# Transformer block stack with gated feed-forward, several attention forms and retention

A Trainium2 kernel in Tile, and a series of changes to it. Each change is traced through the code, then its result is given.

`Stream` cuts all weights into 390 chunks of 128 by 1024 values: a DMA fills a `raw` tile (4 slots), ScalarE copies it as the high half of a `whl` tile (5 slots), and VectorE subtracts to get the low half. `lin` takes weight slices with `get` and sums three products per k-tile with `mm3` into a PSUM tile of `pp` (3 slots), which an `evac` function then takes. The residual stays in SBUF as `H`; `prep` scales it into `X`, split in two halves, and gathers the squares for the norms. `mixer` and `layer` run lists of attention units with further projections queued as `fillers`, and `swiglu` and `mlp` are the feed-forward parts. The framework orders engines by semaphores that it derives from the tile accesses, and frees a slot once every access to its tile is done.

## The inputs

The reference program's inputs, by name, type and shape:

~~~text
x: float32 [1, 256, 1024]
positions: int32 [1, 256]
norm_ffn1: float32 [1, 1024]
ffn1_gate: float32 [1, 1024, 2816]
ffn1_up: float32 [1, 1024, 2816]
ffn1_down: float32 [1, 2816, 1024]
norm_mix: float32 [1, 1024]
w_in: float32 [1, 1024, 3992]
cmp_pe_k: float32 [1, 32, 64]
cmp_k_w1: float32 [1, 2048, 256]
cmp_k_w2: float32 [1, 256, 64]
cmp_pe_v: float32 [1, 32, 64]
cmp_v_w1: float32 [1, 2048, 256]
cmp_v_w2: float32 [1, 256, 64]
swa_sinks: float32 [1, 8]
w_branch_a: float32 [1, 512, 1024]
w_branch_b: float32 [1, 512, 1024]
w_out: float32 [1, 1024, 1024]
norm_ffn2: float32 [1, 1024]
ffn2_gate: float32 [1, 1024, 2816]
ffn2_up: float32 [1, 1024, 2816]
ffn2_down: float32 [1, 2816, 1024]
norm_final: float32 [1024]
g_mix_2: float32 [2, 1024]
w_in_2: float32 [2, 1024, 2760]
g_q_2: float32 [2, 768]
w_uq_2: float32 [2, 768, 768]
g_kv_2: float32 [2, 256]
w_ukv_2: float32 [2, 256, 1024]
g_ret_2: float32 [2, 256]
w_out_2: float32 [2, 1024, 1024]
g_mlp_2: float32 [2, 1024]
w_ff1_2: float32 [2, 1024, 4096]
w_ff2_2: float32 [2, 4096, 1024]
g_final_2: float32 [1024]
~~~

## The kernel

This version passes the check below. Parts that the changes do not touch are left out, as marked.

~~~python
import math
from collections import deque
from contextlib import ExitStack
import numpy as np
import concourse.bass as bass
import concourse.tile as tile
from concourse import mybir
F32 = mybir.dt.float32
F32R = mybir.dt.float32r
I32 = mybir.dt.int32
AF = mybir.ActivationFunctionType
ALU = mybir.AluOpType
AX = mybir.AxisListType
P = 128
S = 256
D = 1024
KT = D // P
FF = 2816
FF2 = 4096
NEG = -1e30
CH = 1024
NCH = 390
LOOK = 3
NSLOT = 38
def _perm64():
    return np.concatenate([np.arange(0, 16), np.arange(32, 48), np.arange(16, 32), np.arange(48, 64)])
PERM = _perm64()
def _cols(parts):
    return np.concatenate([np.asarray(p) for p in parts])
def _heads(base, width, heads, perm=None):
    perm = np.arange(width) if perm is None else perm
    return _cols([base + h * width + perm for h in heads])
def _rope_consts(dim, perm):
# ... lines 34 to 41 left out
    return np.tile(c, (r, 1)).astype(np.float32), np.tile(s, (r, 1)).astype(np.float32)
def _constants():
# ... lines 44 to 47 left out
    d = np.tile(PERM, 2)
# ... lines 49 to 57 left out
    for t in range(2):
        tok = t * P + np.arange(P)[:, None]
        vis = ((b * 16 + 31)[None, :] <= tok) & (b < 15)[None, :]
        va.append(np.tile(np.where(vis, 0.0, NEG), (1, 2)))
        vm.append(np.tile(np.where(vis, 1.0, 0.0), (1, 2)))
# ... lines 63 to 69 left out
    c["bmv"] = bmv
    c["bd"] = np.where(g == (np.arange(P)[None, :] // 64), 1.0 / 64, 0.0)
    c["C64"], c["S64"] = _rope_consts(64, PERM)
    c["C32"], c["S32"] = _rope_consts(32, np.arange(32))
# ... lines 74 to 78 left out
CONST = _constants()
PARAMS = [
# ... lines 81 to 83 left out
EARLY = ["idf", "inv", "sgn"]
LATE = ["visa", "vism", "bmk", "bmv", "bd"]
LAYER = ["C64", "S64", "C32", "S32", "dec", "maskA", "maskC"]
# ... lines 87 to 103 left out
OFF, NEARLY, NLATE, NCST = _offsets()
_W1 = (512, 128, 128, 128, 128, 128, 128, 24, 512, 64, 64, 1024, 1024)
_N1 = ("nq", "kc", "vc", "ksl", "vsl", "kwn", "vwn", "ng", "sq", "sk", "sv", "ga", "gb")
O1 = dict(zip(_N1, np.concatenate([[0], np.cumsum(_W1)])[:-1].tolist()))
_W2 = (768, 256, 32, 256, 64, 64, 256, 32, 8, 256, 256, 256, 256)
_N2 = ("cq", "ckv", "kr", "aq", "ak", "av", "qi", "ki", "wi", "rq", "rk", "rv", "rg")
O2 = dict(zip(_N2, np.concatenate([[0], np.cumsum(_W2)])[:-1].tolist()))
class Stream:
    def __init__(self, nc, dram, raw, whl):
        self.nc, self.dram, self.raw, self.whl = nc, dram, raw, whl
        self.loaded, self.col, self.cur = 0, CH, -1
        self.tiles, self.specs = {}, []
    def pre(self, upto):
        nc = self.nc
        while self.loaded < min(upto, NCH):
            c = self.loaded
            r = self.raw.tile([P, CH], F32, name="raw", tag="raw")
            nc.sync.dma_start(r, self.dram[c])
            w = self.whl.tile([P, 2, CH], F32R, name="whl", tag="whl")
            nc.scalar.activation(w[:, 0, :], r, AF.Copy)
            nc.vector.tensor_tensor(out=w[:, 1, :], in0=r, in1=w[:, 0, :].bitcast(F32), op=ALU.subtract)
            self.tiles[c] = w
            self.loaded += 1
    def get(self, name, rows, cols):
        n = len(cols)
        if self.col + n > CH:
            self.cur += 1
            self.col = 0
            self.tiles.pop(self.cur - 1, None)
            self.pre(self.cur + 1 + LOOK)
        w, o = self.tiles[self.cur], self.col
        self.specs.append((self.cur, o, name, rows, cols))
        self.col += n
        return w[0 : len(rows), 0, o : o + n], w[0 : len(rows), 1, o : o + n]
class Net:
    def __init__(self, ctx, tc, w, cst, pos, xT, out, dbg=None):
        self.tc, self.nc = tc, tc.nc
        nc = self.nc
        E = ctx.enter_context
        self.cp = E(tc.tile_pool(name="cp", bufs=1))
        raw = E(tc.tile_pool(name="rawp", bufs=4))
        whl = E(tc.tile_pool(name="whlp", bufs=LOOK + 2))
        self.tp = E(tc.tile_pool(name="tp", bufs=2))
        self.sp = E(tc.tile_pool(name="sp", bufs=4))
        PS = bass.MemoryType.PSUM
        self.pp = E(tc.tile_pool(name="pp", bufs=3, space=PS))
        self.pss = E(tc.tile_pool(name="pss", bufs=2, space=PS))
        self.pst = E(tc.tile_pool(name="pst", bufs=1, space=PS))
        self.pso = E(tc.tile_pool(name="pso", bufs=2, space=PS))
        E(tc.manual_schedule())
        self.W = Stream(nc, w, raw, whl)
        self.cst_d, self.pos_d, self.out_d, self.xT_d = cst, pos, out, xT
        self.dbg = dbg
        self.fillers = deque()
        self.free = deque(range(NSLOT))
        self.owner = {}
        self.H = [self.cp.tile([P, S], F32, name=f"h{d}") for d in range(KT)]
        self.X = [self.cp.tile([P, 2, S], F32R, name=f"x{d}") for d in range(KT)]
        self.cst = self.cp.tile([P, NLATE], F32, name="cst")
    def c(self, name, rows=P):
        o, w = OFF[name]
        return self.cst[0:rows, o : o + w]
    def take(self, shape=(P, 2, S), dtype=F32R):
        i = self.free.popleft()
        t = self.cp.tile(list(shape), dtype, name="slot", tag=f"slot{i}")
        self.owner[id(t)] = (i, t)
        return t
    def give(self, *ts):
        for t in ts:
            self.free.append(self.owner.pop(id(t))[0])
    def values(self):
        t = self.take((P, 2, 192))
        self.nc.gpsimd.memset(t[:, :, 64:128].bitcast(F32), 0.0)
        return t
    def put_values(self, t, src):
        v = t.rearrange("p i (b c) -> p i b c", c=64)
        self.nc.scalar.activation(v[:, 0, 0::2, :], src, AF.Copy)
        self.nc.vector.tensor_tensor(out=v[:, 1, 0::2, :], in0=src, in1=v[:, 0, 0::2, :].bitcast(F32), op=ALU.subtract)
    def t256(self, name="t256"):
        return self.tp.tile([P, S], F32, name=name, tag="t256", bufs=8)
    def dump(self, name, ap):
        if self.dbg is not None and name in self.dbg:
            self.nc.sync.dma_start(self.dbg[name], ap if ap.dtype == F32 else ap.bitcast(F32))
    def split(self, dst, src, n=S):
        nc = self.nc
        nc.scalar.activation(dst[:, 0, :n], src, AF.Copy)
        nc.vector.tensor_tensor(out=dst[:, 1, :n], in0=src, in1=dst[:, 0, :n].bitcast(F32), op=ALU.subtract)
    def fill(self, ns):
        while ns > 0 and self.fillers:
            try:
                ns -= next(self.fillers[0])
            except StopIteration:
                self.fillers.popleft()
    def drain(self):
        while self.fillers:
            self.fill(1e9)
    def run(self, gen):
        for _ in gen:
            pass
    def mm3(self, o, ah, al, bh, bl, start, stop):
        mm = self.nc.tensor.matmul
        mm(o, lhsT=ah, rhs=bh, start=start, stop=False)
        mm(o, lhsT=ah, rhs=bl, start=False, stop=False)
        mm(o, lhsT=al, rhs=bh, start=False, stop=stop)
    def lin(self, name, rows, cols, xs, evac):
        p = self.pp.tile([P, 512], F32, name="p", tag="p")
        o = p[0 : len(cols), 0:S]
        n = len(rows)
        for k in range(n):
            wh, wl = self.W.get(name, rows[k], cols)
            x = xs[k]
            self.mm3(o, wh, wl, x[0 : len(rows[k]), 0, :], x[0 : len(rows[k]), 1, :], k == 0, k == n - 1)
            yield 321.0
        evac(o)
    def nat(self, name, rows, cols, xs, evac):
        ps = [self.pp.tile([P, 512], F32, name="p", tag="p") for _ in range(2)]
# ... lines 220 to 230 left out
    KROWS = [np.arange(k * P, k * P + P) for k in range(32)]
    def prep(self, d, gain, acc="ssum", sq_gain=None):
        nc, X, H = self.nc, self.X, self.H
        nc.vector.tensor_scalar(out=X[d][:, 0, :], in0=H[d], scalar1=gain[:, d : d + 1], scalar2=None, op0=ALU.mult)
        nc.vector.scalar_tensor_tensor(
            out=X[d][:, 1, :], in0=H[d], scalar=gain[:, d : d + 1], in1=X[d][:, 0, :].bitcast(F32),
            op0=ALU.mult, op1=ALU.subtract)
        self.sumsq(d, self.ss[0])
        if sq_gain is not None:
            self.sumsq(d, self.ss[1], sq_gain)
    def sumsq(self, d, s, sq_gain=None):
        nc = self.nc
        kw = {} if sq_gain is None else {"scale": sq_gain[:, d : d + 1]}
        if d == 0:
            nc.scalar.activation(s, self.H[d], AF.Square, **kw)
        else:
            q = self.t256("sq")
            nc.scalar.activation(q, self.H[d], AF.Square, **kw)
            nc.gpsimd.tensor_tensor(out=s, in0=s, in1=q, op=ALU.add)
    def colsum(self, s):
        p = self.pst.tile([P, 512], F32, name="t", tag="t")
        for t in range(2):
            self.nc.tensor.matmul(p[:, t : t + 1], lhsT=s[:, t * P : t * P + P], rhs=self.ones, start=True, stop=True)
        return p[:, 0:2]
    def rsqrt2(self, dst, p, inv_n, pre=None):
        nc = self.nc
        m = self.sp.tile([P, 2], F32, name="m2", tag="m2")
        src = p
        if pre is not None:
            u = self.sp.tile([P, 2], F32, name="u2", tag="u2")
            nc.vector.tensor_tensor(out=u, in0=p, in1=pre, op=ALU.mult)
            src = u
        nc.vector.tensor_scalar(out=m, in0=src, scalar1=inv_n, scalar2=1e-6, op0=ALU.mult, op1=ALU.add)
        nc.gpsimd.tensor_tensor(out=dst, in0=m, in1=self.mh, op=ALU.pow)
    def bcast(self, dst, rs):
        p = self.pst.tile([P, 512], F32, name="t", tag="t")
        for t in range(2):
            self.nc.tensor.matmul(
                p[:, t * P : t * P + P], lhsT=rs[:, t : t + 1].to_broadcast([P, P]), rhs=self.c("idf"),
                start=True, stop=True)
        self.nc.scalar.activation(dst, p[:, 0:S], AF.Copy)
    def norm1(self):
        self.rsqrt2(self.rs, self.colsum(self.ss[0]), 1.0 / D)
    def norm2(self):
        self.bcast(self.R, self.rs)
    def swiglu(self, pre, gain_next, **kw):
        nc = self.nc
        NT = FF // P
        F = []
        rows = self.KROWS[:KT]
        def act(pg, pu):
            a = self.t256("a")
            nc.vector.tensor_tensor(out=a, in0=pg, in1=self.R, op=ALU.mult)
            th = self.t256("th")
            nc.scalar.activation(th, a, AF.Tanh, scale=0.5)
            nc.vector.scalar_tensor_tensor(out=a, in0=th, scalar=1.0, in1=a, op0=ALU.add, op1=ALU.mult)
            nc.vector.tensor_tensor(out=th, in0=pu, in1=a, op=ALU.mult)
            f = self.take()
            self.split(f, th)
            F.append(f)
        got = []
        for ft in range(NT):
            cols = np.arange(ft * P, ft * P + P)
            self.run(self.lin(pre + "_gate", rows, cols, self.X, got.append))
            if ft == 0:
                self.norm1()
            self.run(self.lin(pre + "_up", rows, cols, self.X, got.append))
            if ft == 0:
                self.norm2()
            act(*got)
            got.clear()
        for d in range(KT):
            def evac(p, d=d):
                t = self.t256("dn")
                nc.vector.tensor_tensor(out=t, in0=p, in1=self.R, op=ALU.mult)
                nc.vector.scalar_tensor_tensor(
                    out=self.H[d], in0=t, scalar=0.25, in1=self.H[d], op0=ALU.mult, op1=ALU.add)
                self.prep(d, gain_next, **kw)
            self.run(self.lin(pre + "_down", self.KROWS[:NT], np.arange(d * P, d * P + P), F, evac))
        self.give(*F)
    def mlp(self, l, gain_next, last):
        nc = self.nc
        NT = FF2 // P
        F = []
        got = []
        def act(p):
            r = self.t256("r")
            nc.scalar.activation(r, p, AF.Relu)
            nc.vector.tensor_tensor(out=r, in0=r, in1=r, op=ALU.mult)
            f = self.take()
            self.split(f, r)
            F.append(f)
        for ft in range(NT):
            self.run(self.lin(f"w_ff1_{l}", self.KROWS[:KT], np.arange(ft * P, ft * P + P), self.X, act))
            if ft == 0:
                self.norm1()
# ... lines 327 to 330 left out
        for d in range(KT):
            def evac(p, d=d):
                t = self.t256("dn")
                nc.vector.tensor_tensor(out=t, in0=p, in1=R2, op=ALU.mult)
                nc.vector.tensor_tensor(out=self.H[d], in0=self.H[d], in1=t, op=ALU.add)
                if last:
                    self.sumsq(d, self.ss[0])
                else:
                    self.prep(d, gain_next)
            self.run(self.lin(f"w_ff2_{l}", self.KROWS[:NT], np.arange(d * P, d * P + P), F, evac))
        self.give(*F)
    SHUF = [i ^ 16 for i in range(32)]
    def rope(self, p, C, Sn, dst, rows=P):
        r = self.rope_f32(p, C, Sn, rows)
        self.split(dst[0:rows], r)
    def rope_f32(self, p, C, Sn, rows=P):
        nc = self.nc
        sh = self.t256("sh")[0:rows]
        nc.vector.stream_shuffle(sh, p, self.SHUF)
        t = self.t256("rt")[0:rows]
        nc.vector.tensor_tensor(out=t, in0=p, in1=C, op=ALU.mult)
        nc.vector.tensor_tensor(out=sh, in0=sh, in1=Sn, op=ALU.mult)
        nc.vector.tensor_tensor(out=t, in0=t, in1=sh, op=ALU.add)
        return t
    def tab(self, name):
        return self.cp.tile([P, S], F32, name=f"tab_{name}", tag=f"tab_{name}")
    def s_mm(self, u):
        nc = self.nc
        s = self.pss.tile([P, 512], F32, name="s", tag="s")
# ... lines 360 to 371 left out
    def softmax(self, u):
        nc = self.nc
        s = u["s"]
        if u["kind"] == "ret":
            t = self.tp.tile([P, 384], F32, name="P", tag="P", bufs=3)
# ... lines 377 to 379 left out
            pt = self.tp.tile([P, 2, 384], F32R, name="PT", tag="PT", bufs=2)
# ... lines 381 to 383 left out
        nm = self.sp.tile([P, 2], F32, name="nm", tag="nm")
        nc.vector.tensor_reduce(out=nm[:, 0:1], in_=s[:, 0:128], axis=AX.X, op=ALU.max, negate=True)
        nc.vector.tensor_reduce(out=nm[:, 1:2], in_=s[:, 128:384], axis=AX.X, op=ALU.max, negate=True)
        sm = self.sp.tile([P, 2], F32, name="sm", tag="sm")
        Pt = self.tp.tile([P, 384], F32, name="P", tag="P", bufs=3)
# ... lines 389 to 393 left out
        if h is not None:
            es = self.sp.tile([P, 2], F32, name="es", tag="es")
            nc.scalar.activation(es, nm, AF.Exp, bias=self.c("sink")[:, h : h + 1])
            nc.vector.tensor_tensor(out=sm, in0=sm, in1=es, op=ALU.add)
        ri = self.sp.tile([P, 2], F32, name="ri", tag="ri")
# ... lines 399 to 404 left out
    def transp(self, u):
        if u["kind"] == "ret":
            return
        t = self.pst.tile([P, 512], F32, name="t", tag="t")
        for b in range(3):
            self.nc.tensor.transpose(t[:, b * P : b * P + P], u["P"][:, b * P : b * P + P], self.c("idf"))
        pt = self.tp.tile([P, 2, 384], F32R, name="PT", tag="PT", bufs=2)
        self.split(pt, t[:, 0:384], 384)
        u["pt"] = pt
    def av(self, u):
        pair = u["pair"]
        if pair.get("o") is None:
            pair["o"] = self.pso.tile([P, 512], F32, name="o", tag="o")[:, 0:S]
# ... lines 418 to 427 left out
    def cmp_av(self, pair, pt, vbd):
        o = pair["o"]
        pair["n"] += 1
        last = pair["n"] == pair["total"]
        self.mm3(o, vbd[:, 0, :], vbd[:, 1, :], pt[:, 0, :], pt[:, 1, :], False, last)
        self.give(pt)
        if last:
            pair["done"](o)
    def out_hl(self, dst):
        def done(o):
            self.split(dst, o)
        return done
# ... lines 440 to 456 left out
    def start(self):
# ... lines 458 to 463 left out
        posi = self.tp.tile([P, S], I32, name="posi", tag="P", bufs=3)
        nc.gpsimd.dma_start(posi, self.pos_d)
        nc.gpsimd.dma_start(self.cst[:, NEARLY:], self.cst_d[:, NEARLY:NLATE])
        self.ones = cp.tile([P, 1], F32, name="ones")
        nc.vector.memset(self.ones, 1.0)
        self.mh = cp.tile([P, 2], F32, name="mh")
        nc.vector.memset(self.mh, -0.5)
        self.ss = [cp.tile([P, S], F32, name="ss0"), self.tab("sl0")]
        self.rs = cp.tile([P, 2], F32, name="rs")
        self.R = cp.tile([P, S], F32, name="R")
# ... lines 474 to 481 left out
        M = 1.5 * 2.0**23
# ... lines 483 to 499 left out
        self.idr = cp.tile([P, P], F32R, name="idr")
        nc.gpsimd.tensor_copy(self.idr, self.c("idf"))
        self.maskA, self.maskC = (cp.tile([P, 384], F32R, name=n) for n in ("maskA", "maskC"))
        for n, m in (("maskA", self.maskA), ("maskC", self.maskC)):
            f = self.tp.tile([P, 384], F32, name="maskf", tag="P", bufs=3)
# ... lines 505 to 507 left out
        self.visa = cp.tile([P, 64], F32R, name="visa")
        nc.gpsimd.tensor_copy(self.visa, self.c("visa"))
        self.nsink = cp.tile([P, 8], F32, name="nsink")
        nc.gpsimd.tensor_scalar(out=self.nsink, in0=self.c("sink"), scalar1=-1.0, scalar2=None, op0=ALU.mult)
    def compress(self, e, pe, dst):
        nc = self.nc
        xt = self.tp.tile([P, 16, 2, 16], F32, name="xc", tag="P", bufs=3)
# ... lines 515 to 535 left out
    def hidden(self, name, x, got):
        nc = self.nc
        p = self.pp.tile([P, 512], F32, name="p", tag="p")
# ... lines 539 to 552 left out
    def hiddenT(self, hd):
        t = self.pst.tile([P, 512], F32, name="t", tag="t")
        for i in range(2):
            self.nc.tensor.transpose(t[:, i * 32 : i * 32 + 32], hd[:, i * P : i * P + P], self.c("idf")[0:32, 0:32])
        g = self.sp.tile([P, 2, 64], F32R, name="gT", tag="gT", bufs=2)
        self.split(g, t[:, 0:64], 64)
        return g
    def mixer(self):
        nc, cp, X = self.nc, self.cp, self.X
        rows = self.KROWS[:KT]
        W = "w_in"
        got = []
        def L(cols, evac):
            return self.lin(W, rows, cols, X, evac)
        def pair_cols(base, j):
            return _cols([base + j * 64 + PERM, base + (4 + j) * 64 + PERM])
# ... lines 569 to 572 left out
        R = self.R
# ... lines 574 to 585 left out
        gates = cp.tile([P, 2, 24], F32, name="gates")
        rsh = self.sp.tile([P, 2], F32, name="rsh")
        nc.vector.tensor_scalar(out=rsh, in0=self.rs, scalar1=0.5, scalar2=None, op0=ALU.mult)
        VB = [[self.values() for _ in range(3)] for _ in range(2)]
        def evac_nat(t, p):
            e = self.tp.tile([P, 384], F32, name="P", tag="P", bufs=3)
            nc.vector.tensor_scalar(out=e[:, 0:320], in0=p[:, 0:320], scalar1=self.rs[:, t : t + 1], scalar2=None, op0=ALU.mult)
            nc.scalar.activation(gates[:, t, :], p[:, 320:344], AF.Tanh, scale=rsh[:, t : t + 1])
            nc.vector.tensor_scalar(out=gates[:, t, :], in0=gates[:, t, :], scalar1=1.0, scalar2=0.5, op0=ALU.add, op1=ALU.mult)
            src = e[:, 0:256].rearrange("p (s g c) -> p s g c", s=2, g=2)
            for s in range(2):
                self.put_values(VB[t][s], src[:, s])
            self.put_values(VB[t][2], e[:, 256:320].unsqueeze(1).to_broadcast([P, 2, 64]))
# ... lines 599 to 614 left out
        kbd = cp.tile([P, 2, 32], F32R, name="kbd")
        vbd = cp.tile([32, 2, P], F32R, name="vbd", tag="work")
        def second():
            p = self.pst.tile([P, 512], F32, name="t", tag="t")
            cc = _cols([PERM, PERM])
            for i in range(2):
                wh, wl = self.W.get("cmp_k_w2", self.KROWS[i], cc)
                s = slice(i * 32, i * 32 + 32)
                self.mm3(p[:, 0:32], wh, wl, gk[:, 0, s], gk[:, 1, s], i == 0, i == 1)
            cc = _cols([np.arange(64), np.arange(64)])
            for i in range(2):
                wh, wl = self.W.get("cmp_v_w2", self.KROWS[i], cc)
                s = slice(i * 32, i * 32 + 32)
                self.mm3(p[0:32, 128:256], gv[:, 0, s], gv[:, 1, s], wh, wl, i == 0, i == 1)
            a = self.sp.tile([P, 3, 2, 16], F32, name="kca", tag="kca", bufs=1)
            pk = p[:, 0:32]
            nc.vector.stream_shuffle(a[:, 0].rearrange("p g b -> p (g b)"), pk, self.SHUF)
            C = self.C1.rearrange("p (b j) -> p j b", j=16)[:, 15, :]
            Sn = self.S1.rearrange("p (b j) -> p j b", j=16)[:, 15, :]
            nc.vector.memset(a[:, 1], 0.0)
            pk = pk.rearrange("p (g b) -> p g b", g=2)
            for g in range(2):
                nc.vector.tensor_tensor(out=a[:, 1, g, 0:15], in0=pk[:, g, 0:15], in1=C[:, 1:16], op=ALU.mult)
                nc.vector.tensor_tensor(out=a[:, 0, g, 0:15], in0=a[:, 0, g, 0:15], in1=Sn[:, 1:16], op=ALU.mult)
            nc.vector.tensor_tensor(out=a[:, 2], in0=a[:, 1], in1=a[:, 0], op=ALU.add)
            af = a[:, 2].rearrange("p g b -> p (g b)")
            nc.vector.scalar_tensor_tensor(out=af, in0=af, scalar=0.0625, in1=self.c("bmk"), op0=ALU.mult, op1=ALU.mult)
            self.split(kbd, af, 32)
            b = self.sp.tile([32, P], F32, name="vca", tag="vca", bufs=1)
            nc.vector.scalar_tensor_tensor(out=b, in0=p[0:32, 128:256], scalar=0.5, in1=self.c("bmv", 32), op0=ALU.mult, op1=ALU.mult)
            self.split(vbd, b, P)
# ... lines 646 to 648 left out
        s = self.pss.tile([P, 512], F32, name="s", tag="s")
# ... lines 650 to 657 left out
        pc = cp.tile([P, 256], F32, name="pcmp", tag="acc")
        p4 = pc.rearrange("p (n b) -> p n b", b=16)
        nm = self.sp.tile([P, 16], F32, name="nmc", tag="nmc", bufs=1)
# ... lines 661 to 663 left out
        ri = self.sp.tile([P, 4, 2, 2], F32, name="ric", tag="ric", bufs=1)
# ... lines 665 to 674 left out
        def cmp_T(j):
            t = self.pst.tile([P, 512], F32, name="t", tag="t")
            for i in range(2):
                nc.tensor.transpose(t[0:32, i * P : i * P + P], pc[:, j * 64 + i * 32 : j * 64 + i * 32 + 32], self.c("idf"))
            x = self.take((32, 2, S))
            self.split(x, t[0:32, 0:S])
            ptc[j] = x
        self.fillers.append(L(_cols([O1["sk"] + PERM, O1["sk"] + PERM]), lambda p: self.rope(p, CR8, SR8, sk)))
        for j in range(4):
            self.fillers.append(L(pair_cols(O1["sq"], j), lambda p, j=j: self.rope(p, CR, SR, sq[j])))
        THs = [self.take((P, 2, S), F32) for _ in range(8)]
        TH = [THs[i // 2][:, i % 2, :] for i in range(16)]
        def evac_gate(p, i):
            a = self.t256("ga")
            nc.vector.tensor_tensor(out=a, in0=p, in1=R, op=ALU.mult)
            nc.scalar.activation(TH[i], a, AF.Tanh, scale=0.5)
        for i in range(16):
            base = O1["ga"] if i < 8 else O1["gb"]
            cc = np.arange(base + (i % 8) * P, base + (i % 8) * P + P)
            self.fillers.append(L(cc, lambda p, i=i: evac_gate(p, i)))
        OA = [self.take() for _ in range(4)]
        OB = [self.take() for _ in range(4)]
        units = []
        def V(t, s, g):
            return lambda i: VB[t][s][:, i, g * 64 : g * 64 + P]
        for j in range(4):
            pair = {"total": 5, "done": self.out_hl(OA[j])}
            for g in range(2):
                for s, k in ((0, ksl), (1, kwn)):
                    col = 8 * (s + 1) + 4 * g + j
                    u = {"kind": "sm", "q": (nq[j], (g * 64, g * 64 + 64)), "k": (k, (g * 64, g * 64 + 64)),
                         "mask": self.maskC, "gate": gates[:, :, col], "v": (V(0, s, g), V(1, s, g)), "pair": pair}
                    units.append(u)
            units[-2]["post"] = lambda j=j: cmp_T(j)
            units[-1]["post"] = lambda j=j, pair=pair: self.cmp_av(pair, ptc[j], vbd)
        for j in range(4):
            pair = {"total": 2, "done": self.out_hl(OB[j])}
            for g in range(2):
                units.append({"kind": "sm", "q": (sq[j], (g * 64, g * 64 + 64)), "k": (sk, (g * 64, g * 64 + 64)),
                              "mask": self.maskA, "sink": 4 * g + j, "v": (V(0, 2, g), V(1, 2, g)), "pair": pair})
        self.attend(units, 2600)
        self.drain()
        self.give(ksl, kwn, sk, *nq, *sq, *VB[0], *VB[1])
        for j in range(4):
            self.dump(f"oa{j}", OA[j])
            self.dump(f"ob{j}", OB[j])
        brows = [_cols([np.arange(j * 64, j * 64 + 64), np.arange((4 + j) * 64, (4 + j) * 64 + 64)]) for j in range(4)]
        M = []
        for d in range(KT):
            cc = np.arange(d * P, d * P + P)
            self.run(self.lin("w_branch_a", brows, cc, OA, got.append))
            self.run(self.lin("w_branch_b", brows, cc, OB, got.append))
            ma, mb = self.t256("ma"), self.t256("mb")
            nc.vector.scalar_tensor_tensor(out=ma, in0=TH[d], scalar=1.0, in1=got[0], op0=ALU.add, op1=ALU.mult)
            nc.vector.scalar_tensor_tensor(out=mb, in0=TH[8 + d], scalar=1.0, in1=got[1], op0=ALU.add, op1=ALU.mult)
            nc.vector.tensor_tensor(out=ma, in0=ma, in1=mb, op=ALU.add)
            m = self.take()
            self.split(m, ma)
            M.append(m)
            got.clear()
        self.give(*OA, *OB, *THs)
        for d in range(KT):
            def evac(p, d=d):
                nc.vector.scalar_tensor_tensor(out=self.H[d], in0=p, scalar=0.5, in1=self.H[d], op0=ALU.mult, op1=ALU.add)
                self.prep(d, self.c("g2"))
            self.run(self.lin("w_out", rows, np.arange(d * P, d * P + P), M, evac))
        self.give(*M)
    def join(self):
        nc = self.nc
        self.rs1 = self.cp.tile([P, 2], F32, name="rs1")
# ... lines 745 to 747 left out
        r2 = self.sp.tile([P, 2], F32, name="r2", tag="r2")
# ... lines 749 to 751 left out
    def layer(self, l):
        nc, cp, X = self.nc, self.cp, self.X
        rows = self.KROWS[:KT]
        W = f"w_in_2_{l}"
        got = []
        def L(cols, evac):
            return self.lin(W, rows, cols, X, evac)
        R, rs = self.R, self.rs
        tabs = [self.take((P, 2, S), F32) for _ in range(2)]
        dect = [self.take((P, 2, S), F32) for _ in range(2)]
        for i, t in enumerate(tabs + dect):
            o = OFF["C64"][0] + 512 * i
            nc.gpsimd.dma_start(t, self.cst_d[:, o : o + 512].rearrange("p (a b) -> p a b", a=2))
        comb, qi = self.take(), [self.take() for _ in range(2)]
        self.run(L(_cols([O2["ak"] + PERM, O2["kr"] + np.arange(32), O2["ki"] + np.arange(32)]), got.append))
        if l == 0:
            self.join()
        else:
            self.norm1()
        qic = lambda i: np.arange(O2["qi"] + i * P, O2["qi"] + i * P + P)
        self.run(L(qic(0), got.append))
        self.norm2()
        CA, SA, CI, SI = (self.tab(n) for n in ("a", "b", "d", "e"))
        CC, SC = self.tab("c"), self.tab("s")
# ... lines 776 to 780 left out
        for dst, a, b in ((CC, CA, CI), (SC, SA, SI)):
            nc.vector.tensor_scalar(out=dst[0:64], in0=a[0:64], scalar1=0.125, scalar2=None, op0=ALU.mult)
            nc.vector.tensor_copy(dst[64:128], b[64:128])
        self.rope(got[0], CC, SC, comb)
        self.rope(got[1], CI, SI, qi[0])
        got.clear()
        self.run(L(qic(1), lambda p: self.rope(p, CI, SI, qi[1])))
        kb = [self.take() for _ in range(4)]
        for t in kb:
            nc.gpsimd.memset(t.bitcast(F32), 0.0)
        for h in range(4):
            for i in range(2):
                o = kb[i * 2 + h // 2][h * 32 : h * 32 + 32, h % 2, :]
                if h % 2:
                    nc.scalar.activation(o, comb[96:128, i, :].bitcast(F32), AF.Copy)
                else:
                    nc.gpsimd.tensor_copy(o, comb[96:128, i, :].bitcast(F32))
        ak = self.take()
        nc.gpsimd.tensor_copy(ak[0:64], comb[0:64].bitcast(F32))
        nc.gpsimd.tensor_copy(ak[64:128], comb[0:64].bitcast(F32))
        wi = cp.tile([P, 2, 8], F32, name="wi")
        VB = [[self.values() for _ in range(3)] for _ in range(2)]
        def evac_nat(t, p):
            e = self.tp.tile([P, 384], F32, name="P", tag="P", bufs=3)
# ... lines 805 to 808 left out
            for s in range(2):
                self.put_values(VB[t][s], src[:, s])
            self.put_values(VB[t][2], e[:, 256:320].unsqueeze(1).to_broadcast([P, 2, 64]))
        cc = _cols([np.arange(O2["rv"], O2["rv"] + 256), np.arange(O2["av"], O2["av"] + 64), np.arange(O2["wi"], O2["wi"] + 8)])
        self.run(self.nat(W, rows, cc, X, evac_nat))
        def comp(base, n, gain):
            ts = [self.take() for _ in range(n)]
            acc = self.tab("rq" if n == 6 else "rkv")
            def ev(p, i):
                nc.scalar.activation(ts[i][:, 0, :], p, AF.Copy, scale=gain[:, i : i + 1])
                nc.vector.scalar_tensor_tensor(out=ts[i][:, 1, :], in0=p, scalar=gain[:, i : i + 1],
                                               in1=ts[i][:, 0, :].bitcast(F32), op0=ALU.mult, op1=ALU.subtract)
                if i == 0:
                    nc.scalar.activation(acc, p, AF.Square)
                else:
                    q = self.t256("sq")
                    nc.scalar.activation(q, p, AF.Square)
                    nc.gpsimd.tensor_tensor(out=acc, in0=acc, in1=q, op=ALU.add)
            gens = [L(np.arange(base + i * P, base + i * P + P), lambda p, i=i: ev(p, i)) for i in range(n)]
            return ts, acc, gens
        ckv, akv, gkv = comp(O2["ckv"], 2, self.c(f"gkv{l}"))
        cq, aq_, gq = comp(O2["cq"], 6, self.c(f"gq{l}"))
        self.run(gkv[0])
        acc = cp.tile([P, 384], F32, name="acc", tag="acc")
        mD = self.maskC.bitcast(F32)
        first = [True, True]
        def idx(i, t):
            for half in range(2):
                s = self.pss.tile([P, 512], F32, name="s", tag="s")
                n = 128 if t == 0 else 256
                o = s[:, 0 : 2 * n]
                q = slice(t * P, t * P + P)
                kk = lambda a: kb[a * 2 + half][:, :, 0:n]
                self.mm3(o, qi[i][:, 0, q], qi[i][:, 1, q], kk(0), kk(1), True, True)
                r = self.tp.tile([P, 512], F32, name="rel", tag="P", bufs=3)
                nc.scalar.activation(r[:, 0 : 2 * n], o, AF.Relu)
                a = acc[:, 0:128] if t == 0 else acc[:, 128:384]
                for hh in range(2):
                    h = i * 4 + half * 2 + hh
                    rr, ww = r[:, hh * n : hh * n + n], wi[:, t, h : h + 1]
                    if first[t]:
                        nc.vector.tensor_scalar(out=a, in0=rr, scalar1=ww, scalar2=None, op0=ALU.mult)
                    else:
                        nc.vector.scalar_tensor_tensor(out=a, in0=rr, scalar=ww, in1=a, op0=ALU.mult, op1=ALU.add)
                    first[t] = False
        self.run(gkv[1])
        r2 = self.sp.tile([P, 2], F32, name="r2", tag="r2")
        nc.vector.tensor_tensor(out=r2, in0=rs, in1=rs, op=ALU.mult)
        rkv = cp.tile([P, 2], F32, name="rkv")
        rq = cp.tile([P, 2], F32, name="rqs")
        def fac(dst, acc_, n, extra):
            self.rsqrt2(dst, self.colsum(acc_), 1.0 / n, pre=r2)
            nc.vector.scalar_tensor_tensor(out=dst, in0=dst, scalar=extra, in1=rs, op0=ALU.mult, op1=ALU.mult)
        RKV, RQ = self.tab("rkv"), self.tab("rq")
        top = []
        def topk():
            work = cp.tile([P, 384], F32, name="work", tag="work")
            diag = lambda x: x.rearrange("p (b c) -> p b c", c=P)[:, 0::2, :]
            nc.vector.tensor_tensor(out=diag(acc), in0=diag(acc), in1=diag(mD), op=ALU.add)
            m8 = self.sp.tile([P, 2, 8], F32, name="m8", tag="m8", bufs=2)
            for t, sl in ((0, slice(0, 128)), (1, slice(128, 384))):
# ... lines 870 to 876 left out
            m = cp.tile([P, 384], F32R, name="maskT")
            nc.vector.tensor_tensor(out=diag(work), in0=diag(work), in1=diag(mD), op=ALU.add)
            nc.vector.tensor_copy(m, work)
            top.append(m)
        tk = topk()
        def tstep(n):
            for _ in range(n):
                next(tk, None)
# ... lines 885 to 897 left out
        VM = [[self.values() for _ in range(4)] for _ in range(2)]
        def evac_v(t, p):
            e = self.tp.tile([P, 512], F32, name="rel", tag="P", bufs=3)
            nc.vector.tensor_scalar(out=e, in0=p, scalar1=rkv[:, t : t + 1], scalar2=None, op0=ALU.mult)
            src = e.rearrange("p (s g c) -> p s g c", s=4, g=2)
            for s in range(4):
                self.put_values(VM[t][s], src[:, s])
# ... lines 905 to 910 left out
        def ev_k(p, j):
            for a in range(2):
                h = 2 * j + a
                e = self.t256("ke")
                nc.vector.tensor_tensor(out=e[0:64], in0=p[a * 64 : a * 64 + 64], in1=RKV[a * 64 : a * 64 + 64], op=ALU.mult)
                self.split(kh[h][0:64], e[0:64])
                nc.gpsimd.tensor_copy(kh[h][64:96], comb[64:96].bitcast(F32))
        for j in range(4):
            cc = _cols([(2 * j + a) * 128 + np.arange(64) for a in range(2)])
            self.run(self.lin(ukv, rows[:2], cc, ckv, lambda p, j=j: ev_k(p, j)))
            if j == 0:
                self.bcast(RQ, rq)
                CQ, SQ = self.tab("c"), self.tab("s")
# ... lines 924 to 929 left out
        def ev_r(p, i):
            t = self.rope_f32(p, CQ, SQ)
            r = self.tab("de"[i])
            nc.gpsimd.tensor_copy(r, t)
            rop[i] = r
# ... lines 935 to 945 left out
        def LQ(cols, evac):
            return self.lin(uq, self.KROWS[:6], cols, cq, evac)
        def qrope(i):
            return LQ(_cols([(4 * i + a) * 96 + 64 + np.arange(32) for a in range(4)]), lambda p: ev_r(p, i))
        def qnope(j):
            return LQ(_cols([(2 * j + a) * 96 + np.arange(64) for a in range(2)]), lambda p: ev_q(p, j))
        rqk = [[None, None], [None, None]]
        aqt = [None, None]
        def tgt(store, i, C, Sn):
            def ev(p):
                t = self.take()
                self.rope(p, C, Sn, t)
                store[i] = t
            return ev
# ... lines 960 to 966 left out
        def ev_g(p, i):
            a = self.t256("rg")
            nc.vector.tensor_tensor(out=a, in0=p, in1=R, op=ALU.mult)
            nc.scalar.activation(sl[i], a, AF.Tanh, scale=0.5)
            nc.vector.scalar_tensor_tensor(out=sl[i], in0=sl[i], scalar=1.0, in1=a, op0=ALU.add, op1=ALU.mult)
        F = self.fillers
        F.append(qrope(0))
# ... lines 974 to 980 left out
        OM, OD, OR = [None] * 4, [None] * 2, [None] * 2
        def done(store, i):
            def f(o):
                store[i] = self.take()
                self.split(store[i], o)
            return f
        def V(buf, t, s, g):
            return lambda i: buf[t][s][:, i, g * 64 : g * 64 + P]
        gret = self.c(f"gret{l}")
        later = []
        def ret_done(i):
            def f(o):
                xc = self.tab(f"R{i + 1}")
                nc.scalar.activation(xc, o, AF.Copy)
                p = self.pst.tile([P, 512], F32, name="t", tag="t")[:, 0:S]
                nc.tensor.matmul(p, lhsT=self.c("bd"), rhs=xc, start=True, stop=True)
                nc.vector.tensor_tensor(out=xc, in0=xc, in1=p, op=ALU.subtract)
                sq = self.t256("sqr")
                nc.scalar.activation(sq, xc, AF.Square)
                later.append((i, xc, sq))
            return f
        def ret_fin():
            i, xc, sq = later.pop(0)
            p = self.pst.tile([P, 512], F32, name="t", tag="t")[:, 0:S]
            nc.tensor.matmul(p, lhsT=self.c("bd"), rhs=sq, start=True, stop=True)
            v = self.t256("var")
            nc.vector.tensor_scalar(out=v, in0=p, scalar1=1e-6, scalar2=None, op0=ALU.add)
            nc.gpsimd.tensor_tensor(out=v, in0=v, in1=self.mh[:, 0:1].to_broadcast([P, S]), op=ALU.pow)
            g = self.sp.tile([P, 1], F32, name="gh", tag="gh")
            nc.vector.tensor_scalar(out=g, in0=gret[:, i : i + 1], scalar1=0.5, scalar2=None, op0=ALU.mult)
            nc.vector.scalar_tensor_tensor(out=v, in0=xc, scalar=g, in1=v, op0=ALU.mult, op1=ALU.mult)
            nc.vector.tensor_tensor(out=v, in0=v, in1=sl[i], op=ALU.mult)
            OR[i] = self.take()
            self.split(OR[i], v)
        units = []
        for i in range(2):
            pair = {"total": 2, "done": ret_done(i)}
            for g in range(2):
                r = (g * 64, g * 64 + 64)
                units.append({"kind": "ret", "q": (rqk[0][i], r), "k": (rqk[1][i], r), "dec": dect[i][:, g, :],
                              "v": (V(VB, 0, i, g), V(VB, 1, i, g)), "pair": pair})
        for j in range(4):
            pair = {"total": 2, "done": done(OM, j)}
            for g in range(2):
                h = 2 * j + g
                u = {"kind": "sm", "q": (None, (0, 96)), "head": h, "k": (kh[h], (0, 96)), "mask": self.maskC,
                     "v": (V(VM, 0, j, g), V(VM, 1, j, g)), "pair": pair}
                def post(h=h, j=j):
                    self.give(kh[h], qh[h])
                    if h % 2:
                        self.give(VM[0][j], VM[1][j])
                    if h in (1, 3):
                        ret_fin()
                u["post"] = post
                units.append(u)
        for i in range(2):
            pair = {"total": 2, "done": done(OD, i)}
            for g in range(2):
                r = (g * 64, g * 64 + 64)
                units.append({"kind": "sm", "q": (None, r), "k": (ak, r),
                              "v": (V(VB, 0, 2, g), V(VB, 1, 2, g)), "pair": pair})
        units[3]["post"] = lambda: self.give(*rqk[0], *rqk[1], *dect, VB[0][0], VB[0][1], VB[1][0], VB[1][1])
        def mla_pre(u):
            def f():
                tstep(1)
                while qh[u["head"]] is None:
                    self.fill(1)
                u["q"] = (qh[u["head"]], (0, 96))
            return f
        def dsa_pre(u, i):
            def f():
                tstep(99)
                while aqt[i] is None:
                    self.fill(1)
                u["q"] = (aqt[i], u["q"][1])
                u["mask"] = top[0]
            return f
# ... lines 1058 to 1076 left out
        for d in range(KT):
            def evac(p, d=d):
                nc.vector.tensor_tensor(out=self.H[d], in0=p, in1=self.H[d], op=ALU.add)
                self.prep(d, self.c(f"gmlp{l}"))
            self.run(self.lin(f"w_out_2_{l}", rows, np.arange(d * P, d * P + P), ctx, evac))
        self.give(*ctx)
    def finish(self):
        nc = self.nc
        self.norm1()
        self.norm2()
        for d in range(KT):
            nc.vector.scalar_tensor_tensor(out=self.H[d], in0=self.H[d], scalar=self.c("gfin")[:, d : d + 1], in1=self.R,
                                           op0=ALU.mult, op1=ALU.mult)
            nc.sync.dma_start(self.out_d[d * P : d * P + P, :], self.H[d])
    def dumpH(self, n):
        for d in range(KT):
            self.dump(f"{n}{d}", self.H[d])
    def build(self):
# ... lines 1095 to 1099 left out
        gfm = self.cp.tile([P, 8], F32, name="gfm")
# ... lines 1101 to 1112 left out
def _weights(i):
    w = {n: i[n][0] for n in ("ffn1_gate", "ffn1_up", "ffn1_down", "w_in", "cmp_k_w1", "cmp_k_w2", "cmp_v_w1", "cmp_v_w2",
                              "w_branch_a", "w_branch_b", "w_out", "ffn2_gate", "ffn2_up", "ffn2_down")}
    for l in range(2):
        for n in ("w_in_2", "w_uq", "w_ukv", "w_out_2", "w_ff1", "w_ff2"):
            w[f"{n}_{l}"] = i[n if n.endswith("_2") else n + "_2"][l]
    return w
def _pack(specs, w):
    a = np.zeros((NCH, P, CH), np.float32)
    for c, o, name, rows, cols in specs:
# ... lines 1123 to 1129 left out
def _columns(v):
    return v.reshape(-1, P).T
# ... lines 1132 to 1147 left out
def _build(nc, dbg=None):
    dr = lambda n, s, dt, k="ExternalInput": nc.dram_tensor(n, s, dt, kind=k).ap()
# ... lines 1150 to 1158 left out
    return st.specs
def _arrays(i, specs):
    return {
        "in_w": _pack(specs, _weights(i)),
        "in_cst": _small(i),
        "in_pos": np.ascontiguousarray(np.broadcast_to(i["positions"][0][None, :], (P, S))),
        "in_xT": np.ascontiguousarray(i["x"][0].T),
    }
def kernel(**inputs):
    import concourse.bacc as _bacc
    from concourse.bass_utils import run_bass_kernel_spmd as _run
    i = {n: np.asarray(v) for n, v in inputs.items()}
    nc = _bacc.Bacc("TRN2", target_bir_lowering=False, num_devices=1)
    specs = _build(nc)
    r = _run(nc, [_arrays(i, specs)], core_ids=[0])
    got = np.asarray(r.results[0]["out_0"])
    return np.ascontiguousarray(got.T).reshape(1, S, D)
~~~

## The check

Each version is built for the chip and then run in the instruction-level simulator with its race detector on. The run must end, and the outputs must be finite and agree with the reference within bounds. A version can fail by a data race (a PSUM bank conflict among them), a semaphore race, a deadlock, NaN or inf, wrong values, a read of memory that it has not written, or a refusal by the build. The simulator fills memory that was never written with NaN and refuses most reads of bytes that still belong to an earlier tile. Tile gives a tile its slot at its first write; tiles of one tag take their slots in the order in which the code first writes them, while other ready work may be reordered; a deadlock over slots is found when the kernel is built.

## Change 1, to the kernel above

~~~diff
--- before.py
+++ after.py
@@ -112,7 +112,7 @@
     def __init__(self, nc, dram, raw, whl):
         self.nc, self.dram, self.raw, self.whl = nc, dram, raw, whl
         self.loaded, self.col, self.cur = 0, CH, -1
-        self.tiles, self.specs = {}, []
+        self.tiles, self.specs, self.last = {}, [], None
     def pre(self, upto):
         nc = self.nc
         while self.loaded < min(upto, NCH):
@@ -121,9 +121,16 @@
             nc.sync.dma_start(r, self.dram[c])
             w = self.whl.tile([P, 2, CH], F32R, name="whl", tag="whl")
             nc.scalar.activation(w[:, 0, :], r, AF.Copy)
-            nc.vector.tensor_tensor(out=w[:, 1, :], in0=r, in1=w[:, 0, :].bitcast(F32), op=ALU.subtract)
+            if self.last is not None:
+                self.second(*self.last)
+            self.last = (r, w)
             self.tiles[c] = w
             self.loaded += 1
+        if self.loaded == NCH and self.last is not None:
+            self.second(*self.last)
+            self.last = None
+    def second(self, r, w):
+        self.nc.vector.tensor_tensor(out=w[:, 1, :], in0=r, in1=w[:, 0, :].bitcast(F32), op=ALU.subtract)
     def get(self, name, rows, cols):
         n = len(cols)
         if self.col + n > CH:
@@ -278,15 +285,17 @@
         NT = FF // P
         F = []
         rows = self.KROWS[:KT]
-        def act(pg, pu):
-            a = self.t256("a")
+        def gate(pg):
+            a, th = self.t256("a"), self.t256("th")
             nc.vector.tensor_tensor(out=a, in0=pg, in1=self.R, op=ALU.mult)
-            th = self.t256("th")
             nc.scalar.activation(th, a, AF.Tanh, scale=0.5)
             nc.vector.scalar_tensor_tensor(out=a, in0=th, scalar=1.0, in1=a, op0=ALU.add, op1=ALU.mult)
-            nc.vector.tensor_tensor(out=th, in0=pu, in1=a, op=ALU.mult)
+            return a
+        def up(pu, a):
+            t = self.t256("f")
+            nc.vector.tensor_tensor(out=t, in0=pu, in1=a, op=ALU.mult)
             f = self.take()
-            self.split(f, th)
+            self.split(f, t)
             F.append(f)
         got = []
         for ft in range(NT):
@@ -294,11 +303,13 @@
             self.run(self.lin(pre + "_gate", rows, cols, self.X, got.append))
             if ft == 0:
                 self.norm1()
+            else:
+                a = gate(got.pop())
             self.run(self.lin(pre + "_up", rows, cols, self.X, got.append))
             if ft == 0:
                 self.norm2()
-            act(*got)
-            got.clear()
+                a = gate(got.pop(0))
+            up(got.pop(), a)
         for d in range(KT):
             def evac(p, d=d):
                 t = self.t256("dn")
@@ -723,9 +734,9 @@
         for d in range(KT):
             cc = np.arange(d * P, d * P + P)
             self.run(self.lin("w_branch_a", brows, cc, OA, got.append))
-            self.run(self.lin("w_branch_b", brows, cc, OB, got.append))
             ma, mb = self.t256("ma"), self.t256("mb")
             nc.vector.scalar_tensor_tensor(out=ma, in0=TH[d], scalar=1.0, in1=got[0], op0=ALU.add, op1=ALU.mult)
+            self.run(self.lin("w_branch_b", brows, cc, OB, got.append))
             nc.vector.scalar_tensor_tensor(out=mb, in0=TH[8 + d], scalar=1.0, in1=got[1], op0=ALU.add, op1=ALU.mult)
             nc.vector.tensor_tensor(out=ma, in0=ma, in1=mb, op=ALU.add)
             m = self.take()
@@ -999,16 +1010,29 @@
                 nc.scalar.activation(sq, xc, AF.Square)
                 later.append((i, xc, sq))
             return f
+        def ret_var():
+            i, xc, sq = later[0]
+            p = self.pst.tile([P, 512], F32, name="t", tag="t")
+            for t in range(2):
+                nc.tensor.matmul(p[:, 2 * t : 2 * t + 2], lhsT=sq[:, t * P : t * P + P], rhs=self.c("bd")[:, 0::64],
+                                 start=True, stop=True)
+            v = self.sp.tile([P, 2, 2], F32, name="rvar", tag="rvar")
+            vf = v.rearrange("p t g -> p (t g)")
+            nc.vector.tensor_scalar(out=vf, in0=p[:, 0:4], scalar1=1e-6, scalar2=None, op0=ALU.add)
+            nc.gpsimd.tensor_tensor(out=vf, in0=vf, in1=self.mh[:, 0:1].to_broadcast([P, 4]), op=ALU.pow)
+            x = self.t256("rvx")
+            nc.vector.tensor_copy(x.rearrange("p (n c) -> p n c", c=64), vf.unsqueeze(2).to_broadcast([P, 4, 64]))
+            later[0] = (i, xc, x)
         def ret_fin():
-            i, xc, sq = later.pop(0)
+            i, xc, rv = later.pop(0)
             p = self.pst.tile([P, 512], F32, name="t", tag="t")[:, 0:S]
-            nc.tensor.matmul(p, lhsT=self.c("bd"), rhs=sq, start=True, stop=True)
+            for t in range(2):
+                nc.tensor.matmul(p[:, t * P : t * P + P], lhsT=rv[:, t * P : t * P + P],
+                                 rhs=self.c("idf"), start=True, stop=True)
             v = self.t256("var")
-            nc.vector.tensor_scalar(out=v, in0=p, scalar1=1e-6, scalar2=None, op0=ALU.add)
-            nc.gpsimd.tensor_tensor(out=v, in0=v, in1=self.mh[:, 0:1].to_broadcast([P, S]), op=ALU.pow)
             g = self.sp.tile([P, 1], F32, name="gh", tag="gh")
             nc.vector.tensor_scalar(out=g, in0=gret[:, i : i + 1], scalar1=0.5, scalar2=None, op0=ALU.mult)
-            nc.vector.scalar_tensor_tensor(out=v, in0=xc, scalar=g, in1=v, op0=ALU.mult, op1=ALU.mult)
+            nc.vector.scalar_tensor_tensor(out=v, in0=xc, scalar=g, in1=p, op0=ALU.mult, op1=ALU.mult)
             nc.vector.tensor_tensor(out=v, in0=v, in1=sl[i], op=ALU.mult)
             OR[i] = self.take()
             self.split(OR[i], v)
@@ -1029,6 +1053,8 @@
                     self.give(kh[h], qh[h])
                     if h % 2:
                         self.give(VM[0][j], VM[1][j])
+                    if h in (0, 2):
+                        ret_var()
                     if h in (1, 3):
                         ret_fin()
                 u["post"] = post
~~~

The change issues each `whl` low-half subtraction one chunk later, splits `act` into `gate` and `up`, reads the first branch result before `w_branch_b`, and computes the retention variance per token in `ret_var`. Two things are to be checked: whether every chunk's `w[:, 1, :]` is written before a matmul reads it, and whether `later[0]` holds the matching `rvx` tile, still intact, when `ret_fin` pops it.

`get` calls `self.pre(self.cur + 1 + LOOK)` with `LOOK = 3`, so chunks up to `cur + 3` are loaded. Loading chunk c+1 issues `self.second(*self.last)` for chunk c; only the newest chunk lacks its low half, three ahead of `cur`. At `self.loaded == NCH` that one is issued too. Every `w[:, 1, :]` is written before its matmuls, and a `raw` tile, held one load longer, fits 4 slots.

`ret_done` appends i = 0 and 1 from units that stand ahead of the heads. Head 0's post replaces `later[0]`, head 1's pops it; heads 2 and 3 do so for i = 1. `rvx` keeps its slot, one of eight, until `ret_fin` reads it; `sq`, which held a slot of that tag until `ret_fin` before the change, is now free after the products in `ret_var`, so no more slots are held than before. Its column 128t + 64g + c holds the factor of token block t and group g, and the product with `idf` turns it into the layout of `xc`. A second `start=True` clears status bits, not data (the Trainium skill, PSUM page).

In `swiglu`, `got.pop(0)` at ft = 0, after `norm2`, and `got.pop()` later both yield the gate product. The first write of `ma` needs, of the two branch results, only `got[0]`.

Verdict: it passes the check.

Result: the version passed the check.

## Change 2, on top of change 1

~~~diff
--- before.py
+++ after.py
@@ -303,8 +303,6 @@
             self.run(self.lin(pre + "_gate", rows, cols, self.X, got.append))
             if ft == 0:
                 self.norm1()
-            else:
-                a = gate(got.pop())
             self.run(self.lin(pre + "_up", rows, cols, self.X, got.append))
             if ft == 0:
                 self.norm2()
@@ -1053,8 +1051,6 @@
                     self.give(kh[h], qh[h])
                     if h % 2:
                         self.give(VM[0][j], VM[1][j])
-                    if h in (0, 2):
-                        ret_var()
                     if h in (1, 3):
                         ret_fin()
                 u["post"] = post
~~~

The change removes the `else` branch that calls `gate` in `swiglu` and the call of `ret_var` for heads 0 and 2. Two things are to be checked: whether the `a` passed to `up` comes from the same `ft` as the tile that `got.pop()` returns, and whether the third entry that `ret_fin` pops from `later` is the inverse standard deviation its matmul expects.

`swiglu` makes 2816 / 128 = 22 passes over `ft`. At ft = 0, `a = gate(got.pop(0))` takes the gate product and `up(got.pop(), a)` the up product. At ft = 1 no line calls `gate`. `got` holds gate 1 and up 1, `got.pop()` returns up 1, and `a` still names the tile of ft = 0. That tile keeps its `t256` slot because every later `up` reads it, so the read is legal and only its content is wrong. Gate 1 stays in `got` unread. In 21 of 22 passes `F` receives up of `ft` times the activated gate of 0; the `_down` product sums these and `evac` adds them to `self.H[d]`.

`ret_done` appends `(i, xc, sq)`, and no line now replaces that entry. `ret_fin` pops `sq` as `rv`, so its products with `idf` give transposed squares, with no mean, no 1e-6 and no power of -0.5, and `xc` is multiplied by them.

The first fault acts from the second pass of a `swiglu` call, the second only at heads 1 and 3 of a `layer`. Neither stops execution, and the outputs disagree with the reference.

Verdict: it gives wrong values.

Result: the version gave wrong values.

~~~text
output 0 (1, 256, 1024): relative error 1.415e+00 (under 2e-2 is asked for); farthest at (0, 249, 544): -2.7319555282592773 for 4.2739081382751465
~~~

## Change 3, on top of change 1

~~~diff
--- before.py
+++ after.py
@@ -303,8 +303,6 @@
             self.run(self.lin(pre + "_gate", rows, cols, self.X, got.append))
             if ft == 0:
                 self.norm1()
-            else:
-                a = gate(got.pop())
             self.run(self.lin(pre + "_up", rows, cols, self.X, got.append))
             if ft == 0:
                 self.norm2()
@@ -734,9 +732,9 @@
         for d in range(KT):
             cc = np.arange(d * P, d * P + P)
             self.run(self.lin("w_branch_a", brows, cc, OA, got.append))
+            self.run(self.lin("w_branch_b", brows, cc, OB, got.append))
             ma, mb = self.t256("ma"), self.t256("mb")
             nc.vector.scalar_tensor_tensor(out=ma, in0=TH[d], scalar=1.0, in1=got[0], op0=ALU.add, op1=ALU.mult)
-            self.run(self.lin("w_branch_b", brows, cc, OB, got.append))
             nc.vector.scalar_tensor_tensor(out=mb, in0=TH[8 + d], scalar=1.0, in1=got[1], op0=ALU.add, op1=ALU.mult)
             nc.vector.tensor_tensor(out=ma, in0=ma, in1=mb, op=ALU.add)
             m = self.take()
~~~

The change removes the `else` branch that calls `gate` in `swiglu` and moves the `w_branch_b` product ahead of the `ma` computation in `mixer`. Two things are to be checked: whether the tile in `got[0]` keeps its `pp` slot until `ma` is computed, and whether the `a` passed to `up` is computed from the gate product of the same `ft`.

In `mixer`, `lin` takes one `pp` tile per product, and `pp` has `bufs=3`. `self.drain()` has emptied the fillers before this loop. For each `d` the tiles of `w_branch_a` and `w_branch_b` are both live, which is 2 of 3 slots. The first is released only after its last reader, the first instruction that writes `ma`, so the second product takes another slot. `got` is [a, b] when `got[0]` and `got[1]` are read, and `got.clear()` ends the pass. This place holds.

In `swiglu`, 2816 / 128 = 22 passes fill `F`. At ft = 0, after `norm2`, `a = gate(got.pop(0))` uses gate 0 and `up(got.pop(), a)` up 0. At ft = 1 only the two `lin` calls run before `up`, `got` becomes [gate 1, up 1], `got.pop()` gives up 1, and `a` is still bound to the tile of gate 0. Gate 1 remains in the list; at ft = 2 the list is [gate 1, gate 2, up 2], and again only the last is popped.

No gate product after the first of a `swiglu` call is read. 21 of 22 `F` tiles carry the wrong factor, `_down` sums them, and `evac` adds the sum to `self.H[d]`, so the output values are wrong.

Verdict: it gives wrong values.

Result: the version gave wrong values.

~~~text
output 0 (1, 256, 1024): relative error 1.370e+00 (under 2e-2 is asked for); farthest at (0, 43, 625): -3.231983184814453 for 3.5254876613616943
~~~
